# A change to a kernel

A Trainium2 kernel in Tile. Each change is traced through the code before it is run; then its result is given, and at the end why.

## The inputs

From the reference program:

~~~python
D_MODEL = 1024
BATCH = 1
SEQ = 512
DEPTH = 4
N_MIXERS = 4
N_A = (DEPTH + 3) // 4
N_B = (DEPTH + 2) // 4
N_C = (DEPTH + 1) // 4
N_D = DEPTH // 4
A_HEADS = 4
A_DV = D_MODEL // A_HEADS
A_DK = A_DV // 2
A_CHUNK = 64
A_IN = 2 * A_HEADS * A_DK + 2 * A_HEADS * A_DV + 2 * A_HEADS
B_HEAD_DIM = 64
B_Q_HEADS = D_MODEL // B_HEAD_DIM
B_KV_HEADS = B_Q_HEADS // 8
B_WINDOW = 128
B_BLOCK = 128
B_IN = (B_Q_HEADS + 2 * B_KV_HEADS) * B_HEAD_DIM
C_EXPAND = 128
C_HEADS = D_MODEL // C_EXPAND
C_DK = C_EXPAND
C_DV = D_MODEL // C_HEADS
C_CHUNK = 16
C_IN = 2 * C_HEADS * C_DK + 2 * C_HEADS * C_DV
D_HEAD_DIM = 64
D_HEADS = D_MODEL // (2 * D_HEAD_DIM)
D_QBLOCK = 128
D_IN = 3 * D_HEADS * 2 * D_HEAD_DIM
ROPE_THETA = 500000.0
ROT_FRAC = 4
FFN_HIDDEN = -(-8 * D_MODEL // (3 * 256)) * 256
DEEPNORM_ALPHA = (2 * DEPTH) ** 0.25
DEEPNORM_BETA = (8 * DEPTH) ** -0.25
F32 = jnp.float32
kernel_name = "hybrid_interleaved_mlstm_swa_hgrn2_diffattn"
~~~

The reference program's inputs, by name, type and shape:

~~~text
x: float32 [1, 512, 1024]
c: float32 [1, 1024]
positions: int32 [1, 512]
ada_w: float32 [4, 2, 1024, 3072]
ada_b: float32 [4, 2, 3072]
ln_g: float32 [4, 2, 1024]
ln_b: float32 [4, 2, 1024]
mlstm_w_in: float32 [1, 1024, 3080]
mlstm_b_gate: float32 [1, 8]
mlstm_norm: float32 [1, 1024]
mlstm_w_out: float32 [1, 1024, 1024]
swa_w_in: float32 [1, 1024, 1280]
swa_sinks: float32 [1, 16]
swa_w_out: float32 [1, 1024, 1024]
hgrn_w_in: float32 [1, 1024, 4096]
hgrn_lower_bounds: float32 [4, 1024]
hgrn_norm: float32 [1, 1024]
hgrn_w_out: float32 [1, 1024, 1024]
diff_w_in: float32 [1, 1024, 3072]
diff_lambda: float32 [1, 4, 64]
diff_norm: float32 [1, 128]
diff_w_out: float32 [1, 1024, 1024]
ffn_w_in: float32 [4, 1024, 5632]
ffn_w_out: float32 [4, 2816, 1024]
~~~

## The kernel

This version passes the check below. Parts that the changes do not touch are left out, as marked.

~~~python
import math
from contextlib import ExitStack
import numpy as np
import concourse.bass as bass
import concourse.tile as tile
from concourse import mybir
from concourse.masks import make_identity
F32 = mybir.dt.float32
F32R = mybir.dt.float32r
I32 = mybir.dt.int32
U8 = mybir.dt.uint8
AF = mybir.ActivationFunctionType
ALU = mybir.AluOpType
AX = mybir.AxisListType
PSUM = bass.MemoryType.PSUM
P = 128
D = 1024
T = 512
KD = D // P
NTT = T // P
DEPTH = 4
HID = 2816
KF = HID // P
FGROUPS = (7, 8, 7)
FPLAIN = (0, 1, 2, KF - 1)
ALPHA = (2 * DEPTH) ** 0.25
LN_EPS = 1e-5
RMS_EPS = 1e-6
ROPE_THETA = 500000.0
LAM_INIT = 0.8 - 0.6 * math.exp(-0.3 * 3)
NEG = -1e30
START = "a" + "w" + "a" + "a" + 6 * "wwaa" + "wwa" + "w"
class Trunk:
    rate, hold, keep = 1, 0, None
    def __init__(self, ctx, tc, a, out):
        self.tc, self.nc, self.a, self.out = tc, tc.nc, a, out
        pool = lambda name, bufs, **k: ctx.enter_context(tc.tile_pool(name=name, bufs=bufs, **k))
        self.const = pool("const", 1)
        self.state = pool("state", 1)
        self.adap = pool("adap", 2)
        self.lnp = pool("lnp", 1)
        self.sm = pool("sm", 2)
        self.ps = pool("ps", 8, space=PSUM)
        self.raw = pool("raw", 7)
        self.wp = pool("wp", 5)
        self.own = None
        self.todo = []
        self.n = 0
    def nm(self, s):
        self.n += 1
        return f"{s}_{self.n}"
    def pools(self, kind):
        if self.own:
            self.own.close()
        self.own = ExitStack()
        pool = lambda name, bufs: self.own.enter_context(self.tc.tile_pool(name=self.nm(name), bufs=bufs))
        if kind == "ffn":
            self.tf, self.pairs, self.mid = pool("tf", 4), pool("pairs", 4), pool("mid", 7)
        else:
            self.big, self.mid = pool("big", 12), pool("mid", 10)
    def b4(self, shape, dt=F32):
        return self.big.tile(shape, dt, tag="b4", name=self.nm("b4"))
    def b2(self, shape, dt=F32):
        return self.mid.tile(shape, dt, tag="b2", name=self.nm("b2"))
    def small(self, shape, tag="sm", dt=F32, bufs=2):
        return self.sm.tile(shape, dt, tag=tag, name=self.nm(tag), bufs=bufs)
    def bank(self):
        return self.ps.tile([P, T], F32, tag="ps", name=self.nm("ps"))
    def setup(self):
        nc, a, c = self.nc, self.a, self.const
        self.ident = c.tile([P, P], F32, name="ident")
        make_identity(nc, self.ident)
        self.xz = self.state.tile([P, KD, T], F32, name="xz")
        self.hh = self.state.tile([P, KD, T], F32R, name="hh")
        self.hl = self.state.tile([P, KD, T], F32R, name="hl")
        self.S = self.state.tile([P, 2, T], F32, name="S")
        self.cond = c.tile([P, D], F32, name="cond")
        nc.sync.dma_start(self.cond, a["c"].partition_broadcast(P))
        nc.scalar.activation(self.cond, self.cond, AF.Silu)
        self.adab = c.tile([P, 8, 24], F32, name="adab")
        nc.scalar.dma_start(self.adab, a["adab"])
        self.ones = c.tile([P, 1], F32, name="ones")
        nc.vector.memset(self.ones, 1.0)
        self.mhalf = c.tile([P, 8], F32, name="mhalf")
        nc.vector.memset(self.mhalf, -0.5)
    def norm_params(self):
        nc, a, c = self.nc, self.a, self.const
        self.lng = c.tile([P, 8, KD], F32, name="lng")
        nc.sync.dma_start(self.lng, a["lng"])
        self.lnb = c.tile([P, 8, KD], F32, name="lnb")
        nc.sync.dma_start(self.lnb, a["lnb"])
        self.algp = c.tile([P, 8, KD], F32, name="algp")
        nc.gpsimd.tensor_scalar(self.algp, self.lng, ALPHA, None, ALU.mult)
        self.albp = c.tile([P, 8, KD], F32, name="albp")
        nc.gpsimd.tensor_scalar(self.albp, self.lnb, ALPHA, None, ALU.mult)
    def ada_column(self, mod, sub, j):
        w = self.raw.tile([P, D], F32, tag="raw", name=self.nm("raw"))
        self.nc.sync.dma_start(w, self.a["ada_w"][sub, j])
        self.nc.vector.tensor_tensor_reduce(
            w, w, self.cond, 1.0, self.adab[:, sub, j : j + 1], ALU.mult, ALU.add, mod[:, j : j + 1]
        )
    def ada_begin(self, sub, js=range(24)):
        mod = self.adap.tile([P, 32], F32, tag="mod", name=self.nm("mod"), bufs=3)
        self.todo += [(sub, lambda j=j: self.ada_column(mod, sub, j)) for j in js]
        return mod
    def ada_steps(self, n=1):
        for _ in range(min(n, len(self.todo))):
            self.todo.pop(0)[1]()
    def ada_cols(self, tag):
        return self.adap.tile([P, KD], F32, tag=tag, name=self.nm(tag), bufs=2)
    def ada_end(self, sub, mod, g, b):
        gp = self.nc.gpsimd
        self.ada_steps(sum(x[0] == sub for x in self.todo))
        gate, hs, hb = (self.ada_cols(x) for x in ("gate", "hs", "hb"))
        gp.tensor_scalar(gate, mod[:, 16:24], 1.0, None, ALU.add)
        gp.tensor_scalar(hb, mod[:, 8:16], 1.0, None, ALU.add)
        gp.tensor_tensor(hs, hb, g, ALU.mult)
        gp.tensor_tensor(hb, hb, b, ALU.mult)
        gp.tensor_tensor(hb, hb, mod[:, 0:8], ALU.add)
        return hs, hb, gate
    def first_input(self, sub, gate):
        nc, gp, V = self.nc, self.nc.gpsimd, self.nc.vector
        mod = self.ada_begin(sub, ())
        hs = self.ada_cols("hs")
        def load(k):
            for j in (KD + k, k):
                self.ada_column(mod, sub, j)
            nc.sync.dma_start(self.xz[:, k, :], self.a["xT"][:, k, :])
        def finish(k):
            V.tensor_scalar(hs[:, k : k + 1], mod[:, KD + k : KD + k + 1], 1.0, None, ALU.add)
            self.modulate(self.xz[:, k, :], hs, mod, k, slice(0, T), gp)
        load(0)
        yield
        for k in range(KD):
            if k + 1 < KD:
                load(k + 1)
                yield
            finish(k)
            yield
        for k in range(KD):
            z = self.xz[:, k, :]
            gp.tensor_scalar(z, z, ALPHA, 0.0, ALU.mult, ALU.add)
        self.todo += [(sub, lambda j=j: self.ada_column(mod, sub, j)) for j in range(16, 24)]
        self.todo.append((sub, lambda: gp.tensor_scalar(gate, mod[:, 16:24], 1.0, None, ALU.add)))
    def weights(self, src, n, eng=None):
        nc = self.nc
        raw = self.raw.tile([P, D], F32, tag="raw", name=self.nm("raw"))
        dst = raw[:, :n]
        if len(src.shape) == 3:
            dst = dst.rearrange("p (a b) -> p a b", a=src.shape[1])
        nc.sync.dma_start(dst, src)
        hi = self.wp.tile([P, D], F32R, tag="wh", name=self.nm("wh"))
        lo = self.wp.tile([P, D], F32R, tag="wl", name=self.nm("wl"))
        nc.scalar.activation(hi[:, :n], raw[:, :n], AF.Copy)
        (eng or nc.vector).tensor_tensor(lo[:, :n], raw[:, :n], hi[:, :n].bitcast(F32), ALU.subtract)
        if self.hold:
            self.hold -= 1
        else:
            self.ada_steps(self.rate)
        return hi, lo
    def mm3(self, ps, lhs, rhs, start, stop):
        nc = self.nc
        nc.tensor.matmul(ps, lhs[0], rhs[0], start=start, stop=False)
        nc.tensor.matmul(ps, lhs[0], rhs[1], start=False, stop=False)
        nc.tensor.matmul(ps, lhs[1], rhs[0], start=False, stop=stop)
    def split_evac(self, hi, lo, ps):
        nc = self.nc
        nc.scalar.activation(hi, ps, AF.Copy)
        nc.vector.tensor_tensor(lo, ps, hi.bitcast(F32), ALU.subtract)
    def run_all(self, gen):
        for _ in gen:
            pass
    def merge(self, *procs):
        live = [[g, float(tot), 0.0] for g, tot in procs]
        while live:
            p = min(live, key=lambda x: x[2] / x[1])
            try:
                p[2] += next(p[0])
            except StopIteration:
                live.remove(p)
        return
        yield
    def pipeline(self, units, skew):
        for step in range(len(units) + skew[-1]):
            for s in reversed(range(len(skew))):
                i = step - skew[s]
                if 0 <= i < len(units):
                    yield next(units[i])
    def proj_cols(self, srcs, split, done):
        ws = []
        for i, x in enumerate(srcs):
            ws.append(self.weights(x, D, self.nc.gpsimd if split == "k" and i in (1, 3) else None))
            if split == "k":
                yield 0.0
        pss = [self.bank() for _ in ws]
        def mm(ps, w, k, t):
            self.mm3(
                ps[:, t],
                [x[:, k * P : (k + 1) * P] for x in w],
                [self.hh[:, k, t], self.hl[:, k, t]],
                k == 0,
                k == KD - 1,
            )
        if split == "k":
            for k in range(KD):
# ... lines 206 to 221 left out
        pss = [self.bank() for _ in range(n)]
        for k in range(KD):
            w = self.weights(src[k], n * P)
            yield 0.0
            for i, ps in enumerate(pss):
                self.mm3(
                    ps,
                    [x[:, i * P : (i + 1) * P] for x in w],
                    [self.hh[:, k, :], self.hl[:, k, :]],
                    k == 0,
                    k == KD - 1,
                )
            if k + 1 < KD:
                yield 0.0
        done(pss)
        yield 0.65 * n * KD
    def proj_tok(self, src, n, done):
        per = min(KD, D // n)
        ws = [
            self.weights(src[:, c * per : (c + 1) * per, :].rearrange("p k c -> p (k c)"), per * n)
            for c in range(KD // per)
        ]
        for pair in range(2):
            pss = [self.bank(), self.bank()]
            for k in range(KD):
                w = ws[k // per]
                o = (k % per) * n
                for i in range(2):
                    t = slice((2 * pair + i) * P, (2 * pair + i + 1) * P)
                    self.mm3(
                        pss[i][:, :n],
                        [self.hh[:, k, t], self.hl[:, k, t]],
                        [x[:, o : o + n] for x in w],
                        k == 0,
                        k == KD - 1,
                    )
                yield 1.3 * n / 512
            for i in range(2):
                done(2 * pair + i, pss[i])
    def out_proj(self, srcs, per, acts, gate, last):
        nc = self.nc
        n = len(acts)
        def mm(ps, w, o, t):
            for k in range(n):
                self.mm3(
                    ps[:, t],
                    [x[:, o + k * P : o + (k + 1) * P] for x in w],
                    [acts[k][:, 0, t], acts[k][:, 1, t]],
                    k == 0,
                    k == n - 1,
                )
        def fold(ps, d, t, busy=False):
            z = self.xz[:, d, t]
            nc.vector.scalar_tensor_tensor(z, ps[:, t], gate[:, d : d + 1], z, ALU.mult, ALU.add)
            if not last:
                return
            s1, s2 = self.S[:, 0, t], self.S[:, 1, t]
            if d == 0:
                nc.gpsimd.tensor_scalar(s1, z, 1.0, 0.0, ALU.mult, ALU.add)
                nc.scalar.activation(s2, z, AF.Square)
                return
            sq = self.lnp.tile([P, T], F32, tag="h", name=self.nm("sq"), bufs=2)[:, t]
            nc.scalar.activation(sq, z, AF.Square)
            (nc.vector if d == KD - 1 or busy else nc.gpsimd).tensor_tensor(s1, s1, z, ALU.add)
            (nc.vector if d == KD - 1 else nc.gpsimd).tensor_tensor(s2, s2, sq, ALU.add)
        halves = (4 * per) if last else 0
        for d0 in range(0, KD - halves, per):
            w = self.weights(srcs[d0 // per], per * n * P)
            for i in range(per):
                ps = self.bank()
                mm(ps, w, i * n * P, slice(0, T))
                fold(ps, d0 + i, slice(0, T))
                yield 0.65 * n
        if last:
            ds = list(range(KD - halves, KD))
            ws = {d: self.weights(srcs[d // per], per * n * P) for d in ds[::per]}
            for half in range(2):
                t = slice(half * 256, half * 256 + 256)
                for d in ds:
                    ps = self.bank()
                    mm(ps, ws[d - d % per], (d % per) * n * P, t)
                    fold(ps, d, t, half == 1)
                    yield 0.33 * n
                if half == 0:
                    yield "A"
    def layer_norm(self, sub, nxt, half):
        nc = self.nc
        V = nc.vector
        t = slice(half * 256, half * 256 + 256)
        ps = self.bank()
        for x in range(2):
            for b in range(2):
                o = half * 256 + b * P
                nc.tensor.matmul(
                    ps[:, 2 * x + b : 2 * x + b + 1], self.S[:, x, o : o + P], self.ones, start=True, stop=True
                )
        s, v = (
            self.lnp.tile([P, w], F32, tag=x, name=self.nm(x), bufs=2)[:, :2] for x, w in (("lns", 38), ("lnv", 2))
        )
        V.tensor_scalar(s, ps[:, 0:2], 1.0 / D, None, ALU.mult)
        V.tensor_tensor(v, s, s, ALU.mult)
        V.scalar_tensor_tensor(v, ps[:, 2:4], 1.0 / D, v, ALU.mult, ALU.subtract)
        V.tensor_scalar(v, v, 0.0, LN_EPS, ALU.max, ALU.add)
        self.rsqrt(v, 2)
        yield 0.5
        st = self.bank().rearrange("p (a b) -> p a b", a=2)
        for x, col in enumerate((s, v)):
            for b in range(2):
                nc.tensor.matmul(
                    st[:, x, b * P : (b + 1) * P],
                    col[:, b : b + 1].to_broadcast([P, P]),
                    self.ident,
                    start=True,
                    stop=True,
                )
        def center(k):
            z = self.xz[:, k, t]
            V.tensor_tensor(z, z, st[:, 0, :], ALU.subtract)
        for k in range(2):
            center(k)
        for k in range(KD):
            if k + 2 < KD:
                center(k + 2)
            z = self.xz[:, k, t]
            V.tensor_tensor(z, z, st[:, 1, :], ALU.mult)
            if nxt is None:
                o = self.b2([P, 256])
                nc.scalar.activation(
                    o, z, AF.Identity, scale=self.lng[:, sub, k : k + 1], bias=self.lnb[:, sub, k : k + 1]
                )
                nc.sync.dma_start(self.out[k * P : (k + 1) * P, t], o)
            else:
                self.modulate(z, *nxt, k, t)
            yield 0.5 if k == 0 else 0.0
    def residual(self, sub):
        for k in range(KD):
            z = self.xz[:, k, :]
            self.nc.scalar.activation(
                z, z, AF.Identity, scale=self.algp[:, sub, k : k + 1], bias=self.albp[:, sub, k : k + 1]
            )
    def modulate(self, z, hs, hb, k, t, eng=None):
        nc = self.nc
        if self.keep is None:
            h = self.lnp.tile([P, T], F32, tag="h", name=self.nm("h"), bufs=2)[:, t]
        else:
            x = (k // 4, t.start // 256)
            if x not in self.keep:
                self.keep[x] = self.raw.tile([P, 4, 256], F32, tag="raw", name=self.nm("H"))
            h = self.keep[x][:, k % 4, :]
        nc.scalar.activation(
            self.hh[:, k, t], z, AF.Identity, scale=hs[:, k : k + 1], bias=hb[:, k : k + 1]
        )
        nc.gpsimd.tensor_scalar(h, z, hs[:, k : k + 1], hb[:, k : k + 1], ALU.mult, ALU.add)
        (eng or nc.vector).tensor_tensor(self.hl[:, k, t], h, self.hh[:, k, t].bitcast(F32), ALU.subtract)
    def t_forms(self):
        nc, V = self.nc, self.nc.vector
        b11, b12, b21, b22 = (self.keep[x] for x in ((0, 0), (0, 1), (1, 0), (1, 1)))
        V.tensor_tensor(b11, b11, b12, ALU.subtract)
        V.tensor_tensor(b12, b22, b12, ALU.subtract)
        V.scalar_tensor_tensor(b22, b11, -1.0, b22, ALU.mult, ALU.subtract)
        V.scalar_tensor_tensor(b21, b22, -1.0, b21, ALU.mult, ALU.subtract)
        lo, hi = slice(0, 256), slice(256, 512)
        hx = lambda k, t: [x[:, k : k + 4, t] for x in (self.hh, self.hl)]
        forms = {1: hx(0, lo), 2: hx(4, lo), 3: hx(4, hi)}
        for i, r in ((6, b22), (5, b11), (7, b12), (4, b21)):
            f = self.tf.tile([P, 2, 4, 256], F32R, tag="tf", name=self.nm("tf"))
            nc.scalar.activation(f[:, 0], r, AF.Copy)
            V.tensor_tensor(f[:, 1], r, f[:, 0].bitcast(F32), ALU.subtract)
            forms[i] = [f[:, 0], f[:, 1]]
        return forms
    def split(self, raw):
        nc = self.nc
        hi = self.wp.tile([P, D], F32R, tag="wh", name=self.nm("wh"))
        lo = self.wp.tile([P, D], F32R, tag="wl", name=self.nm("wl"))
        nc.scalar.activation(hi, raw, AF.Copy)
        nc.vector.tensor_tensor(lo, raw, hi.bitcast(F32), ALU.subtract)
        return hi, lo
    def pair_tile(self):
        return self.pairs.tile([P, 2, 2, T], F32R, tag="pair", name=self.nm("pair"))
    def strassen(self, src, forms, act):
        nc, V = self.nc, self.nc.vector
        R = [None] * 4
        def load(i):
            R[i] = self.raw.tile([P, D], F32, tag="raw", name=self.nm("raw"))
            nc.sync.dma_start(R[i], src[i])
        def product(ps, w, i, first):
            for j in range(2):
                for k in range(4):
                    c = slice(j * 512 + k * P, j * 512 + k * P + P)
                    m = [x[:, k, :] for x in forms[i]]
                    for a, b in ((0, 0), (0, 1), (1, 0)):
                        nc.tensor.matmul(
                            ps[:, j * 256 : j * 256 + 256],
                            w[a][:, c],
                            m[b],
                            start=first and j == k == a == b == 0,
                            stop=k == 3 and a == 1,
                            skip_group_check=True,
                        )
        def copy(ps):
            x = self.b2([P, T])
            nc.scalar.activation(x, ps, AF.Copy)
            return x
        add = lambda o, x, y: V.tensor_tensor(o, x, y, ALU.add)
        load(0)
        w = self.split(R[0])
        b2 = self.bank()
        product(b2, w, 1, True)
        p1 = copy(b2)
        yield
        load(1)
        w = self.split(R[1])
        b1 = self.bank()
        product(b1, w, 2, True)
        add(p1, b1, p1)
        nc.scalar.activation(p1, p1, AF.Silu)
        yield
        load(2)
        load(3)
        add(R[3], R[3], R[2])
        add(R[0], R[0], R[3])
        w = self.split(R[0])
        product(b2, w, 6, False)
        u2 = copy(b2)
        yield
        w = self.split(R[3])
        b3 = self.bank()
        product(b3, w, 5, True)
        yield
        V.tensor_tensor(R[3], R[0], R[2], ALU.subtract)
        w = self.split(R[3])
        product(b2, w, 7, False)
        u3 = copy(b2)
        add(u3, b3, u3)
        yield
        w = self.split(R[2])
        product(b2, w, 4, False)
        halves = act.rearrange("p a j (h t) -> p a h j t", h=2)
        pair = lambda x: x.rearrange("p (j t) -> p j t", j=2)
        def gated(h, s, up):
            V.scalar_tensor_tensor(s, up, -1.0, s, ALU.mult, ALU.mult)
            nc.scalar.activation(halves[:, 0, h], pair(s), AF.Copy)
            V.tensor_tensor(halves[:, 1, h], pair(s), halves[:, 0, h].bitcast(F32), ALU.subtract)
        gated(0, p1, b2)
        yield
        add(R[1], R[1], R[0])
        w = self.split(R[1])
        product(b3, w, 3, False)
        add(u2, b3, u2)
        nc.scalar.activation(u2, u2, AF.Silu)
        gated(1, u2, u3)
        yield
    def ffn(self, layer, gate):
        nc, a = self.nc, self.a
        def gated(tile, j, pg, pu):
            act = tile[:, :, j, :]
            s = self.b2([P, T])
            nc.scalar.activation(s, pg, AF.Silu)
            nc.vector.tensor_tensor(s, pu, s, ALU.mult)
            nc.scalar.activation(act[:, 0, :], s, AF.Copy)
            nc.vector.tensor_tensor(act[:, 1, :], s, act[:, 0, :].bitcast(F32), ALU.subtract)
        self.rate = 0
        src = lambda i: [a["ffn_in"][layer, i, :, x, :] for x in range(2)]
        first = self.proj_cols(
            src(0) + src(1), "t", lambda ps: (gated(pa, 0, ps[0], ps[1]), gated(pa, 1, ps[2], ps[3]))
        )
        for _ in range(2 * KD):
            yield next(first)
        self.pools("ffn")
        pa, pb = self.pair_tile(), self.pair_tile()
        yield from first
        forms = self.t_forms()
        yield from self.proj_cols(src(2), None, lambda ps: gated(pb, 0, *ps))
        acts = [pa[:, :, 0, :], pa[:, :, 1, :], pb[:, :, 0, :]]
        n = (KF - len(FPLAIN)) // 2
        ends = np.cumsum(FGROUPS)
        j0 = 0
        bank = []
        def last(x):
            w = self.weights(src(3)[x], D)
            ps = self.bank()
            for k in range(KD):
                self.mm3(
                    ps,
                    [y[:, k * P : (k + 1) * P] for y in w],
                    [self.hh[:, k, :], self.hl[:, k, :]],
                    k == 0,
                    k == KD - 1,
                )
            bank.append(ps)
        def begin(i):
            act = self.pair_tile()
            return self.strassen(a["ffn_dp"][layer, i], forms, act), act
        cur = begin(0)
# ... lines 516 to 551 left out
    def out_srcs(self, w, half):
        return [
            w[2 * i : 2 * i + 2, :, half * 512 : half * 512 + 512].rearrange("d p c -> p d c") for i in range(KD // 2)
        ]
    def bcast_rows(self, ap, n, tag):
        t = self.state.tile([P, n], F32, tag=tag, name=self.nm(tag))
        self.nc.sync.dma_start(t, ap.partition_broadcast(P))
        return t
    def transpose_out(self, ytok, n, acts):
        nc = self.nc
        for f in range(n):
            ps = self.bank()
            for tt in range(NTT):
                nc.tensor.transpose(
                    ps[:, tt * P : (tt + 1) * P], ytok[:, tt, f * P : (f + 1) * P], self.ident
                )
            act = self.b4([P, 2, T], F32R)
            self.split_evac(act[:, 0, :], act[:, 1, :], ps)
            acts.append(act)
            yield 0.5
    def rsqrt(self, x, n):
        self.nc.gpsimd.tensor_tensor(x, x, self.mhalf[:, :n], ALU.pow)
    def mlstm(self, layer, gate):
        nc, a = self.nc, self.a
        H, DV, SC = 4, 256, 128.0**-0.5
        gp = nc.gpsimd
        cm = self.causal_min()
        sel = self.const.tile([H, H, P], F32, tag="mcA", name="sel")
        nc.vector.memset(sel, 1.0)
        gp.affine_select(sel, sel, [[-1, H], [0, P]], ALU.is_equal, 0.0, base=0, channel_multiplier=1)
        bg = self.const.tile([P, 1], F32, name="bg")
# ... lines 583 to 585 left out
        def qkdone(qk, pss):
            nc.scalar.activation(qk[:, 0, :], pss[0], AF.Copy)
            nc.scalar.activation(qk[:, 1, :], pss[1], AF.Copy, scale=SC)
        def first(pss):
            hold.append(pss[0])
            for h in range(H - 1):
                qkdone(qks[h], pss[1 + 2 * h : 3 + 2 * h])
            nc.scalar.activation(qks[H - 1][:, 0, :], pss[7], AF.Copy)
        def lastk(pss):
            nc.scalar.activation(qks[H - 1][:, 1, :], pss[0], AF.Copy, scale=SC)
# ... lines 596 to 600 left out
        nM = self.const.tile([H, T], F32, tag="mcB", name="nM")
# ... lines 602 to 620 left out
        def proj(h):
# ... lines 622 to 624 left out
            sw = self.b4([P, NTT, DV])
            nc.gpsimd.memset(v[:, :, DV : DV + 2], 1.0)
            def vodone(tt, ps):
                nc.scalar.activation(v[:, tt, :DV], ps[:, :DV], AF.Copy)
                nc.scalar.activation(sw[:, tt, :], ps[:, DV:], AF.Tanh, scale=0.5)
                nc.vector.scalar_tensor_tensor(
                    sw[:, tt, :], sw[:, tt, :], 1.0, wb[:, h * DV : (h + 1) * DV], ALU.add, ALU.mult
                )
            yield from self.proj_tok(a["m_vo"][h], 2 * DV, vodone)
            res[h] = qks[h], v, sw
        def mix(h):
# ... lines 636 to 638 left out
            A = []
# ... lines 640 to 683 left out
        ust = self.const.tile([P, NTT, 64], F32, tag="mcD", name="ust")
        nc.vector.tensor_copy(ust, pt[:, : NTT * 64].rearrange("p (a b) -> p a b", b=64))
        em = self.const.tile([P, NTT, H], F32, name="em")
# ... lines 687 to 694 left out
    def causal_min(self):
        m = self.const.tile([P, P], F32, tag="mcC", name="cmin")
        self.nc.gpsimd.memset(m, 0.0)
        self.nc.gpsimd.affine_select(m, m, [[1, P]], ALU.is_ge, NEG, base=0, channel_multiplier=-1)
        return m
    def rope_tables(self):
# ... lines 701 to 703 left out
        V = nc.vector
        n8 = NTT * 8
        pos = c.tile([P, NTT], I32, name="pos")
        nc.scalar.dma_start(pos, self.a["pos"])
        posf = c.tile([P, NTT], F32, name="posf")
        V.tensor_copy(posf, pos)
        inv = c.tile([P, 8], F32, name="inv")
# ... lines 711 to 713 left out
        co, sn, nsn = (c.tile([P, NTT, 8], F32, name=x) for x in ("cos", "sin", "nsin"))
# ... lines 715 to 733 left out
    def rope(self, dst, ps, tt, nh):
        nc = self.nc
        nc.scalar.activation(dst, ps, AF.Copy)
        v = lambda x, lo: x.rearrange("p (h d) -> p h d", d=64)[:, :, lo : lo + 8]
        bc = lambda x: x[:, tt, :].unsqueeze(1).to_broadcast([P, nh, 8])
        tmp = self.small([P, 2, nh, 8], "rp")
        for i, (x1, x2, sg) in enumerate(((0, 8, self.nsin), (8, 0, self.sin))):
            o = v(dst, x1)
            nc.vector.tensor_tensor(tmp[:, i], v(ps, x2), bc(sg), ALU.mult)
            nc.vector.tensor_tensor(o, v(ps, x1), bc(self.cos), ALU.mult)
            nc.gpsimd.tensor_tensor(o, o, tmp[:, i], ALU.add)
    def band_mask(self, m, base, window):
        g = self.nc.gpsimd
        n = m.shape[-1]
        g.memset(m, 0.0)
        g.affine_select(m, m, [[-1, n]], ALU.is_ge, NEG, base=base, channel_multiplier=1)
        if window:
            g.affine_select(m, m, [[1, n]], ALU.is_ge, NEG, base=window - 1 - base, channel_multiplier=-1)
    def swa(self, layer, gate):
# ... lines 753 to 758 left out
        mask = self.const.tile([P, 2 * P], F32, tag="mcA", name="swamask")
        self.band_mask(mask, P, P)
        sink = self.const.tile([P, 16], F32, name="sink")
        nc.scalar.dma_start(sink, a["s_sink"].partition_broadcast(P))
        kz = self.b4([P, 2, T])
        gp = nc.gpsimd
        gp.memset(kz, 0.0)
        kv_ = self.b4([P, 2, NTT, P])
# ... lines 767 to 769 left out
        def qdone(tt, ps):
            q = self.b2([P, T])
            self.rope(q, ps, tt, 8)
            qts.append(q)
# ... lines 774 to 787 left out
        def kv(tt, ps):
            self.rope(kt[:, tt, :], ps[:, :P], tt, 2)
            nc.scalar.activation(v[:, tt, :], ps[:, P : 2 * P], AF.Copy)
# ... lines 791 to 837 left out
        def attend(js):
            us = []
            for j in js:
                po = []
                us += [unit(j, tb, po) for tb in range(NTT)]
            yield from self.pipeline(us, (0, 5, 6))
# ... lines 844 to 859 left out
    def diff(self, layer, gate):
# ... lines 861 to 866 left out
        mask = self.const.tile([P, T], F32, tag="mcA", name="difmask")
        self.band_mask(mask, T - P, 0)
        nw = self.const.tile([P, P], F32, tag="mcB", name="difnorm")
        nc.scalar.dma_start(nw, a["d_norm"].partition_broadcast(P))
        nc.gpsimd.tensor_scalar(nw, nw, 1.0 - LAM_INIT, None, ALU.mult)
        lv = self.b2([P, 4, 64])
        nc.scalar.dma_start(lv, a["d_lam"].partition_broadcast(P))
        lp = self.const.tile([P, 2], F32, name="lp")
        coef = self.const.tile([P, 2], F32, name="coef")
# ... lines 876 to 884 left out
        def flip(xs, c):
            ps = self.bank()
            for tt in range(NTT):
                nc.tensor.transpose(ps[:, tt * P : (tt + 1) * P], xs[tt][:, c * P : (c + 1) * P], self.ident)
            return ps
        qks = []
        def qkdone(tt, ps):
            x = self.b2([P, T])
            self.rope(x, ps, tt, 8)
            qks.append(x)
        def proj(g):
# ... lines 896 to 898 left out
            def vdone(tt, ps):
                nc.scalar.activation(v[:, tt, :], ps[:, :256], AF.Copy)
# ... lines 901 to 905 left out
            for j in range(2):
# ... lines 907 to 910 left out
                z = self.b4([P, 2, T])
                nc.gpsimd.memset(z[64:, 0, :], 0.0)
                nc.gpsimd.memset(z[:64, 1, :], 0.0)
                ps = flip(qk, 2 + j)
                for m in range(2):
# ... lines 916 to 921 left out
        def unit(g, j, tb, hd):
# ... lines 923 to 941 left out
            nc.vector.tensor_tensor(su, su, coef, ALU.mult)
            nc.gpsimd.tensor_scalar(pr[0][:, :w], pr[0][:, :w], su[:, 0:1], 0.0, ALU.mult, ALU.add)
            nc.vector.scalar_tensor_tensor(
                pr[0][:, :w], pr[1][:, :w], su[:, 1:2], pr[0][:, :w], ALU.mult, ALU.add
# ... lines 946 to 973 left out
        def attend(g):
            us = []
            for j in range(2):
                hd = []
                us += [unit(g, j, tb, hd) for tb in range(NTT)]
            yield from self.pipeline(us, (0, 3, 4, 6))
# ... lines 980 to 984 left out
    def hgrn(self, layer, gate):
        nc, a, c = self.nc, self.a, self.const
        gp, V = nc.gpsimd, nc.vector
        NH, NL = 8, 7
        begun = self.proj_cols(
# ... lines 990 to 994 left out
        masks = c.tile([P, NL, P], U8, tag="mcB", name="hmasks")
# ... lines 996 to 1007 left out
        lb, oml = (c.tile([P, NH], F32, name=x) for x in ("lb", "oml"))
# ... lines 1009 to 1028 left out
        def qfdone(j, pq, pf):
            KQ, q, f = self.b4([P, 2, T]), self.b2([P, T]), self.b2([P, T])
            o, l = oml[:, j : j + 1], lb[:, j : j + 1]
            nc.scalar.activation(f, pf, AF.Sigmoid)
            nc.scalar.activation(KQ[:, 0, :], pf, AF.Sigmoid, scale=-1.0)
            nc.scalar.activation(q, pq, AF.Copy)
            V.tensor_scalar(f, f, o, l, ALU.mult, ALU.add)
            V.tensor_tensor(KQ[:, 1, :], pq, f, ALU.mult)
            gp.tensor_scalar(KQ[:, 0, :], KQ[:, 0, :], o, 0.0, ALU.mult, ALU.add)
            res[j] = KQ, q, f
        def proj_qf(g):
            for j in (2 * g, 2 * g + 1):
                yield from self.proj_cols(
                    [a["h_qf"][j, x] for x in range(2)], None, lambda ps, j=j: qfdone(j, *ps)
                )
# ... lines 1044 to 1046 left out
            def igdone(tt, ps):
                pv = ps.rearrange("p (x h e) -> p x h e", x=2, h=2)
                nc.scalar.activation(v[:, tt], pv[:, 0], AF.Copy)
                nc.scalar.activation(sg[:, tt], pv[:, 1], AF.Sigmoid)
                V.tensor_tensor(sg[:, tt], sg[:, tt], pv[:, 1], ALU.mult)
                gp.tensor_tensor(
                    sg[:, tt], sg[:, tt], wb[:, g * 256 : (g + 1) * 256].rearrange("p (h e) -> p h e", h=2), ALU.mult
                )
# ... lines 1055 to 1057 left out
        def mix(hd):
            KQ, q, f = res[hd]
            blk = lambda x, b: x[:, b * P : (b + 1) * P]
            K, Q = KQ[:, 0, :], KQ[:, 1, :]
            diag = self.b2([P, NTT, P])
            prod = self.b2([P, T])
            off = self.b4([P, 3, 2 * P])
            ps = self.bank()
            for b in range(NTT):
                nc.tensor.matmul(blk(ps, b), blk(K, b), blk(q, b), start=True, stop=True)
            V.tensor_tensor(
                diag,
                ps.rearrange("p (b t) -> p b t", t=P),
                self.ident.unsqueeze(1).to_broadcast([P, NTT, P]),
                ALU.mult,
            )
            yield 0.5
            B, o = f, 0
            for l in range(NL + 2):
                h = 1 << l
                ps = self.bank()
                ps4 = ps.rearrange("p (b t) -> p b t", t=P)
                if l < NL:
                    if h < 32:
                        for b in range(NTT):
                            nc.tensor.matmul(blk(ps, b), blk(K, b), blk(Q, b), start=True, stop=True)
                    else:
                        for s0 in range(0, P, 2 * h):
                            for b in range(NTT):
                                o = b * P + s0
                                nc.tensor.matmul(
                                    ps[s0 : s0 + h, o + h : o + 2 * h],
                                    K[:, o : o + h],
                                    Q[:, o + h : o + 2 * h],
                                    start=True,
                                    stop=True,
                                )
                    if h < 32:
                        V.copy_predicated(
                            diag, masks[:, l, :].unsqueeze(1).to_broadcast([P, NTT, P]), ps4
                        )
                    else:
                        for s0 in range(0, P, 2 * h):
                            r, c = slice(s0, s0 + h), slice(s0 + h, s0 + 2 * h)
                            nc.scalar.activation(diag[r, :, c], ps4[r, :, c], AF.Copy)
                elif l == NL:
                    for i in range(2):
                        nc.tensor.matmul(blk(ps, i), blk(K, 2 * i), blk(Q, 2 * i + 1), start=True, stop=True)
                    nc.scalar.activation(off[:, 0, :], ps[:, : 2 * P], AF.Copy)
                else:
                    for i in range(2):
                        nc.tensor.matmul(
                            ps[:, i * 256 : i * 256 + 256], blk(K, i), Q[:, 256:], start=True, stop=True
                        )
                    nc.scalar.activation(off[:, 1:, :], ps.rearrange("p (b t) -> p b t", b=2), AF.Copy)
                if l < NL + 1:
                    n = T // (2 * h) if l < NL else 1
                    B2 = B.rearrange("p (b t) -> p b t", t=2)
                    if l < NL:
                        K4, Q4 = (x.rearrange("p (b t h) -> p b t h", t=2, h=h) for x in (K, Q))
                        left, right = K4[:, :, 0, :], Q4[:, :, 1, :]
                        bl, br = B2[:, :, 0:1], B2[:, :, 1:2]
                    else:
                        left, right = blk(K, 0).unsqueeze(1), blk(Q, 3).unsqueeze(1)
                        bl, br = B2[:, 1:2, 0:1], B2[:, 0:1, 1:2]
                    gp.tensor_tensor(left, left, br.to_broadcast([P, n, h]), ALU.mult)
                    V.tensor_tensor(right, right, bl.to_broadcast([P, n, h]), ALU.mult)
                    if l < NL:
                        N = prod[:, o : o + n]
                        (gp if n <= 128 else V).tensor_tensor(N, B2[:, :, 0], B2[:, :, 1], ALU.mult)
                        B, o = N, o + n
                yield 0.5
            while len(res[hd]) < 5:
                yield 0.1
            v, sg = res[hd][3:]
            po = self.bank()
            y = self.b2([P, NTT, P])
            ss = self.small([P, NTT], "ss")
            for tb in range(NTT):
                for sb in range(tb + 1):
                    if sb == tb:
                        A = diag[:, tb, :]
                    elif sb // 2 == tb // 2:
                        A = off[:, 0, (tb // 2) * P : (tb // 2 + 1) * P]
                    else:
                        A = off[:, 1 + sb, (tb - 2) * P : (tb - 1) * P]
                    nc.tensor.matmul(blk(po, tb), A, v[:, sb], start=sb == 0, stop=sb == tb)
                nc.scalar.activation(y[:, tb, :], blk(po, tb), AF.Square, accum_out=ss[:, tb : tb + 1])
            V.tensor_scalar(ss, ss, 1.0 / P, RMS_EPS, ALU.mult, ALU.add)
            self.rsqrt(ss, NTT)
            for tb in range(NTT):
                V.scalar_tensor_tensor(
                    y[:, tb, :], blk(po, tb), ss[:, tb : tb + 1], sg[:, tb], ALU.mult, ALU.mult
                )
            yield 2.2
            yield 0.0
            yield from self.transpose_out(y, 1, acts)
        def then(*gens):
            for x in gens:
                yield from x
        yield from begun
        for g in range(4):
            follow = proj_qf(g + 1) if g < 3 else self.out_proj(self.out_srcs(a["h_out"], 0), 2, acts[:4], gate, False)
            fill = then(proj_ig(g), follow)
            for _ in range(3):
                yield next(fill)
            yield from self.merge((mix(2 * g), 9), (mix(2 * g + 1), 9), (fill, 41.6 - 3.9))
        return self.out_srcs(a["h_out"], 1), 2, acts[4:]
    def run(self, plan):
        self.setup()
        self.pools(plan[0][0])
        subs = [2 * l + (k == "ffn") for k, l in plan]
        gate = self.ada_cols("gate")
        start = self.first_input(subs[0], gate)
        begun = {}
        for i, (kind, layer) in enumerate(plan):
            more = i + 1 < len(plan)
            gate = mods[2] if i else gate
            gen = getattr(self, kind)(layer, gate)
            if i == 0:
                for x in START if kind == "mlstm" else "":
                    self.advance(start if x == "a" else gen, 1)
                self.run_all(start)
                self.norm_params()
            if more:
                s, n = subs[i], subs[i + 1]
                for x in subs[i + 1 : i + (3 if kind == "ffn" else 2)]:
                    if x not in begun:
                        begun[x] = self.ada_begin(x)
            self.rate, self.hold = 2 if kind == "mlstm" else 1, 8 if i else 0
            if i > 0:
                ln = self.layer_norm(subs[i - 1], nxt, 1)
                self.advance(gen, 2)
                self.advance(ln, 1)
                self.advance(gen, 2)
                self.run_all(ln)
                self.residual(subs[i - 1])
            while True:
                try:
                    next(gen)
                except StopIteration as e:
                    srcs, per, acts = e.value
                    break
            if more:
                mods = self.ada_end(n, begun[n], self.lng[:, s, :], self.lnb[:, s, :])
            nxt = mods[:2] if more else None
            self.keep = {} if more and plan[i + 1][0] == "ffn" else None
            out = self.out_proj(srcs, per, acts, gate, True)
            while next(out) != "A":
                pass
            ln = self.layer_norm(subs[i], nxt, 0)
            step = 2 // (KD // (4 * per))
            self.advance(out, step)
            self.advance(ln, 1)
            self.advance(out, step)
            self.merge_now((ln, KD), (out, 4 * per - 2 * step))
        ln = self.layer_norm(subs[-1], None, 1)
        self.run_all(ln)
        self.own.close()
    def advance(self, gen, n):
        for _ in range(n):
            next(gen)
    def merge_now(self, *procs):
        live = [[g, n, 0] for g, n in procs]
        while live:
            p = min(live, key=lambda x: x[2] / max(x[1], 0.5))
            p[2] += 1
            if next(p[0], None) is None:
                live.remove(p)
def host(inputs):
    f = lambda n: np.asarray(inputs[n])
    r = {}
    r["xT"] = f("x")[0].T.reshape(KD, P, T).transpose(1, 0, 2)
    r["c"] = f("c")[0]
    r["pos"] = f("positions")[0].reshape(NTT, P).T
    r["ada_w"] = f("ada_w").reshape(8, D, 24, P).transpose(0, 2, 3, 1)
    r["adab"] = f("ada_b").reshape(8, 24, P).transpose(2, 0, 1)
    r["lng"] = f("ln_g").reshape(8, KD, P).transpose(2, 0, 1)
    r["lnb"] = f("ln_b").reshape(8, KD, P).transpose(2, 0, 1)
    w = f("ffn_w_in").reshape(DEPTH, KD, P, 2, KF, P)
    r["ffn_in"] = w[..., FPLAIN, :].transpose(0, 4, 2, 3, 1, 5).reshape(DEPTH, len(FPLAIN), P, 2, D)
    n = (KF - len(FPLAIN)) // 2
    w = w[..., 3 : 3 + 2 * n, :].reshape(DEPTH, 2, 4, P, 2, n, 2, P).transpose(0, 5, 4, 1, 3, 6, 2, 7)
    w = w.reshape(DEPTH, n, 4, P, D)
    r["ffn_dp"] = w[:, :, [0, 1, 3, 2]]
    w = f("ffn_w_out").reshape(DEPTH, KF, P, KD, P)
    r["ffn_out"] = w.transpose(0, 3, 2, 1, 4).reshape(DEPTH, KD, P, KF * P)
    out_w = lambda w, k: w.reshape(k, P, KD, P).transpose(2, 1, 0, 3).reshape(KD, P, k * P)
    rows = lambda w: w.reshape(KD, P, -1).transpose(1, 0, 2)
    w = f("mlstm_w_in")[0]
    qk = w[:, : 2 * 512].reshape(KD, P, 2, 4, P)
    qk = qk.transpose(3, 2, 0, 1, 4).reshape(8, KD, P, P)
    vo = w[:, 1024:3072].reshape(KD, P, 2, 4, 256)
    r["m_vo"] = vo.transpose(3, 1, 0, 2, 4).reshape(4, P, KD, 512)
    g = np.zeros((D, P), w.dtype)
    g[:, 0:4], g[:, 32:36] = w[:, 3072:3076], w[:, 3076:3080]
    r["m_first"] = np.concatenate([g.reshape(1, KD, P, P), qk[:7]], 0).transpose(1, 2, 0, 3).reshape(KD, P, D)
    r["m_k3"] = qk[7].transpose(1, 0, 2).reshape(P, D)
    bg = np.zeros((P, 1), w.dtype)
    bg[0:4, 0], bg[32:36, 0] = f("mlstm_b_gate")[0, :4], f("mlstm_b_gate")[0, 4:]
    r["m_bg"] = bg
    r["m_norm"] = f("mlstm_norm")[0]
    r["m_out"] = out_w(f("mlstm_w_out")[0], KD)
    perm = np.stack([np.arange(8), np.arange(8) + 8], 1).reshape(-1)
    w = f("swa_w_in")[0]
    q = w[:, :1024].reshape(KD, P, 16, 64)[:, :, perm].reshape(KD, P, 2, 512)
    r["s_q"] = q.transpose(2, 1, 0, 3)
    r["s_kv"] = rows(w[:, 1024:])
    r["s_sink"] = f("swa_sinks")[0][perm]
    r["s_out"] = out_w(f("swa_w_out")[0].reshape(16, 64, D)[perm].reshape(D, D), KD)
    w = f("diff_w_in")[0].reshape(KD, P, 3, 4, 256)
    r["d_qk"] = w[:, :, :2].transpose(3, 1, 0, 2, 4).reshape(4, P, KD, 512)
    r["d_v"] = w[:, :, 2].transpose(2, 1, 0, 3)
    r["d_lam"] = f("diff_lambda")[0]
    r["d_norm"] = f("diff_norm")[0]
    r["d_out"] = out_w(f("diff_w_out")[0], KD)
    w = f("hgrn_w_in")[0].reshape(KD, P, 4, 8, P)
    r["h_qf"] = w[:, :, :2].transpose(3, 2, 1, 0, 4).reshape(8, 2, P, D)
    ig = w[:, :, 2:].reshape(KD, P, 2, 4, 256)
    r["h_ig"] = ig.transpose(3, 1, 0, 2, 4).reshape(4, P, KD, 512)
    r["h_lb"] = f("hgrn_lower_bounds").reshape(DEPTH, 8, P).transpose(2, 0, 1)
    r["h_norm"] = f("hgrn_norm")[0]
    r["h_out"] = out_w(f("hgrn_w_out")[0], KD)
    return {k: np.ascontiguousarray(v) for k, v in r.items()}
PLAN = [(m, l) for l, mix in enumerate(("mlstm", "swa", "hgrn", "diff")) for m in (mix, "ffn")]
def build(tc, args, out, plan):
    with ExitStack() as ctx:
        Trunk(ctx, tc, args, out).run(plan)
def kernel(**inputs):
    import concourse.bacc as bacc
    from concourse.bass_utils import run_bass_kernel_spmd
    nc = bacc.Bacc("TRN2", target_bir_lowering=False, num_devices=1, dynamic_dma_scratch_size=2048)
    arrays, args = {}, {}
    for name, a in host(inputs).items():
        arrays[f"in_{name}"] = a
        args[name] = nc.dram_tensor(f"in_{name}", a.shape, mybir.dt.from_np(a.dtype), kind="ExternalInput").ap()
    out = nc.dram_tensor("out_0", (D, T), F32, kind="ExternalOutput").ap()
    with tile.TileContext(nc) as tc:
        build(tc, args, out, PLAN)
    r = run_bass_kernel_spmd(nc, [arrays], core_ids=[0])
    return np.ascontiguousarray(np.asarray(r.results[0]["out_0"]).T)[None]
~~~

## The check

Each version is built for the chip and then run in the instruction-level simulator with its race detector on. The run must end, and the outputs must be finite and agree with the reference within bounds. A version can fail by a data race, a semaphore race, a deadlock, NaN or inf, wrong values, a read of memory that it has not written, or a refusal by the build. The simulator fills memory that was never written with NaN and refuses most reads of bytes that still belong to an earlier tile. Tile gives a tile its slot at its first write; tiles of one tag take their slots in the order in which the code first writes them, while other ready work may be reordered; a deadlock over slots is found when the kernel is built. The race detector takes semaphore waits and drains, with what follows from them, as order. Queue order serves between TensorE's matmuls and transposes, except in the row-tile case below; on another engine it does not order a compute instruction's write after an earlier compute instruction's read, whatever the distance. It also counts as data races, when nothing orders them, two engines on one PSUM bank and 32-partition quadrant, reads included; two matmuls from different row tiles of one tiling mode into one bank and quadrant; and two Pool instructions in which different Q7 cores both read or both write the same 16 partitions, the cores being counted from each operand's start partition. A wait on an engine's compute instruction covers its earlier compute instructions. Most reads of SBUF or PSUM bytes last written under another tensor's name are refused, padding included.

## Change 1, to the kernel above

~~~diff
--- before.py
+++ after.py
@@ -41,7 +41,7 @@
         self.lnp = pool("lnp", 1)
         self.sm = pool("sm", 2)
         self.ps = pool("ps", 8, space=PSUM)
-        self.raw = pool("raw", 7)
+        self.raw = pool("raw", 5); self.hp = pool("hp", 4)
         self.wp = pool("wp", 5)
         self.own = None
         self.todo = []
@@ -55,9 +55,9 @@
         self.own = ExitStack()
         pool = lambda name, bufs: self.own.enter_context(self.tc.tile_pool(name=self.nm(name), bufs=bufs))
         if kind == "ffn":
-            self.tf, self.pairs, self.mid = pool("tf", 4), pool("pairs", 4), pool("mid", 7)
+            self.tf, self.pairs, self.mid = pool("tf", 4), pool("pairs", 3), pool("mid", 7)
         else:
-            self.big, self.mid = pool("big", 12), pool("mid", 10)
+            self.big, self.mid = pool("big", 10), pool("mid", 10)
     def b4(self, shape, dt=F32):
         return self.big.tile(shape, dt, tag="b4", name=self.nm("b4"))
     def b2(self, shape, dt=F32):
@@ -366,7 +366,7 @@
         else:
             x = (k // 4, t.start // 256)
             if x not in self.keep:
-                self.keep[x] = self.raw.tile([P, 4, 256], F32, tag="raw", name=self.nm("H"))
+                self.keep[x] = self.hp.tile([P, 4, 256], F32, tag="hp", name=self.nm("H"))
             h = self.keep[x][:, k % 4, :]
         nc.scalar.activation(
             self.hh[:, k, t], z, AF.Identity, scale=hs[:, k : k + 1], bias=hb[:, k : k + 1]
~~~

### Trace

1. The diff, hunk by hunk.
   - Pool `raw` goes from 7 slots to 5, and a new pool `hp` with 4 slots is opened for the whole kernel.
   - In `pools`, the ffn pool `pairs` goes from 4 to 3, and the mixer pool `big` goes from 12 to 10.
   - In `modulate`, the kept tiles H (`[P, 4, 256]` F32) move from `raw` tag "raw" to `hp` tag "hp". Shape and indices are unchanged.

2. Space. A `raw` tile is 1024 × 4 = 4096 B per partition, and H is 4 × 256 × 4 = 4096 B.
   - Kernel-wide pools: 7 × 4 = 28 KiB becomes (5 + 4) × 4 = 36 KiB, so +8 KiB.
   - ffn: a pair tile `[P, 2, 2, T]` is 2 × 2 × 512 × 4 = 8 KiB, so one fewer is −8 KiB.
   - Mixer: a `b4` tile `[P, 2, T]` is 4 KiB, so two fewer is at least −8 KiB.
   - The sum does not grow in either phase, so no overflow arises from the diff.

3. Does `hp` hold every H at once? The keys are `(k // 4, t.start // 256)` with k from 0 to 7 and two halves, giving (0,0), (1,0), (0,1), (1,1): four tiles for four slots. The last readers are in `t_forms`, where `forms` 4 to 7 are copied into `tf`. The next ffn sets `self.keep = {}` only after that. Each H is written by the `gpsimd.tensor_scalar` before `hl` or `t_forms` reads it. This place holds.

4. Are 5 `raw` slots enough? Inside `strassen`, `load(0)` to `load(3)` keep R[0..3] live together until `add(R[1], R[1], R[0])` and its split. A `weights` or `ada_column` tile is read out straight after its load, so it adds one: 4 + 1 = 5. If the left-out ffn lines start a second `strassen` before the first ends, the count could exceed 5. Those lines are not printed, so this stays undecided.

5. How many pair tiles must live together in an ffn? `FGROUPS = (7, 8, 7)` counts hidden blocks of 128: 22 = KF. `FPLAIN` has 4 blocks, and n = (22 − 4) // 2 = 9 `strassen` calls give two blocks each.
   - Group 1, 7 blocks: `acts = [pa[:, :, 0, :], pa[:, :, 1, :], pb[:, :, 0, :]]` is 3 blocks in 2 tiles, and two strassen acts bring 4 blocks in 2 tiles. Total 4 tiles.
   - Group 2, 8 blocks: four strassen acts, 4 tiles.
   - Group 3, 7 blocks: three strassen acts and the last plain block, up to 4 tiles.

6. Could a group's first tile be released before its fourth is written? `out_proj.mm` runs `for k in range(n)` over all of `acts` inside one PSUM accumulation, and repeats this for each d from 0 to 7. So even d = 0 needs every act of its group, and d = 7 reads `pa` again. The weight tile fits this grouping: at `per` = 1, 8 × 128 = 1024 columns is exactly D. The calls that hand over the groups are in the left-out ffn lines. The printed group sizes, `ends = np.cumsum(FGROUPS)` and `n = len(acts)` indicate one projection per group.

7. The slots by hand in the first ffn (layer 0). `pa` takes slot 0 at the `gated` write and `pb` takes slot 1. The act of `strassen` 0 takes slot 2 when `gated(0, p1, b2)` writes `halves[:, 0, h]`. The act of `strassen` 1 then asks for a fourth slot at its first write. With 3 slots it must wait for `pa` to be released, and that comes after the group's projection reads `pa`. The projection's accumulation also reads the act of `strassen` 1. Each waits on the other for ever. Group 2 closes the same cycle with four strassen acts, independently of `pb`. Reordering of ready work cannot help, because the d = 7 accumulation, which reads `pa` again, cannot get one of the five `wh` slots before an earlier accumulation ends, and each of them reads the act whose write is unallocated.

8. `big` from 12 to 10. In `hgrn`, at the g = 3 stage, there are earlier `acts`, KQ for the pair of heads, `off` for each, and further tiles in lines left out. `mlstm` holds `qks`, `sw`, `v` and acts. The exact peaks depend on omitted lines of mlstm, mix and proj_ig. A peak of 11 or 12 would give the same class of failure, perhaps already in the first mixer.

9. Order hazards. No semaphore, PSUM bank or engine changes. Slot reuse waits are generated from the tile accesses, so fewer slots add waits and do not remove order. No new race or stale read appears.

10. Weighing. The cycle over `pairs` follows from four tiles needed together against three slots, on every schedule. The `big` and `raw` cuts are possible faults of the same kind. The forecast is a slot deadlock found while the kernel is built, before any value is computed.

Verdict before the run: it deadlocks (chance of passing: 4 in 100).

### Result

The version deadlocked.

~~~text
DeadlockException: Deadlock detected!
Tile difmask_17897 (needed by I-17898, InstMemset from kernel.py::748) is waiting for a slot of tag 'mcA' of pool 'const' (bufs=1); all of that tag's slots are held by swamask_5831.
Tile pair_420_2642 (needed by I-2934, InstActivation from kernel.py::463) is waiting for a slot of tag 'pair' of pool 'pairs_380' (bufs=3); all of that tag's slots are held by pair_382_2383, pair_383_2384, pair_399_2478.
Tile wh_494_3233 (needed by I-3235, InstActivation from kernel.py::154) is waiting for a slot of tag 'wh' of pool 'wp' (bufs=5); all of that tag's slots are held by wh_468_3070, wh_472_3099, wh_476_3128, wh_482_3163, wh_488_3198.
Tile raw_502_3272 (needed by I-3273, InstDMACopy from kernel.py::98) is waiting for a slot of tag 'raw' of pool 'raw' (bufs=5); all of that tag's slots are held by raw_453_2936, raw_459_3003, raw_460_3005, raw_493_3231, raw_499_3266.
If the tiles on a line above must be live at the same time, raise bufs= for their tag or give some of them another tag.
  line 1295, in kernel: with tile.TileContext(nc) as tc:
~~~

## Trying a fix

Step 7 found this: `pair_420` is the act of `strassen` 1, and the 3 `pairs` slots are held by `pair_382` (`pa`), `pair_383` (`pb`) and `pair_399` (`strassen` 0). The fourth slot needs 8 KiB, taken from `raw` here; step 8's `big` cut likely hides the same fault.

~~~diff
--- before.py
+++ after.py
@@ -42,5 +42,5 @@
         self.sm = pool("sm", 2)
         self.ps = pool("ps", 8, space=PSUM)
-        self.raw = pool("raw", 5); self.hp = pool("hp", 4)
+        self.raw = pool("raw", 3); self.hp = pool("hp", 4)
         self.wp = pool("wp", 5)
         self.own = None
@@ -56,7 +56,7 @@
         pool = lambda name, bufs: self.own.enter_context(self.tc.tile_pool(name=self.nm(name), bufs=bufs))
         if kind == "ffn":
-            self.tf, self.pairs, self.mid = pool("tf", 4), pool("pairs", 3), pool("mid", 7)
+            self.tf, self.pairs, self.mid = pool("tf", 4), pool("pairs", 4), pool("mid", 7)
         else:
-            self.big, self.mid = pool("big", 10), pool("mid", 10)
+            self.big, self.mid = pool("big", 12), pool("mid", 10)
     def b4(self, shape, dt=F32):
         return self.big.tile(shape, dt, tag="b4", name=self.nm("b4"))
@@ -403,5 +403,5 @@
         R = [None] * 4
         def load(i):
-            R[i] = self.raw.tile([P, D], F32, tag="raw", name=self.nm("raw"))
+            R[i] = self.hp.tile([P, D], F32, tag="hp", name=self.nm("R"))
             nc.sync.dma_start(R[i], src[i])
         def product(ps, w, i, first):
~~~

`pairs` and `big` regain 4 and 12 slots. With `raw` at 3 and `hp` at 4, the space equals the passing kernel's 28 KiB. R[0..3] reuse the H slots after `t_forms`, filling all four. Overlapped `strassen` calls fit if the next starts once R[3] is split, as the pair numbers 399 and 420 suggest. Three `raw` slots suffice for tiles read out at once, and that many were free beside H. A left-out line holding more is the main risk. Chance of passing: 88 in 100.

The patched version passed the check.

The run confirms that four `pairs` slots suffice beside `raw` at 3 and `hp` at 4. It was not run on a chip. The patch cures the fault for the check. It gives up `hp` as a pool for H alone, and two `raw` slots. Restoring `big` to 12 rests on left-out lines, and so does the overlap count for `R`; neither was tested alone, so whether 10 `big` slots fail is not proven.

## Why change 1 failed

The rule comes from the check: a tile gets its slot at its first write, from the `bufs` slots of its tag. Each of the eight accumulations in `out_proj.mm` (d from 0 to 7) reads every tile in `acts`, and the last of them cannot get one of the five `wh` slots before an earlier one ends, so here none of the tiles can be released before the last is written. The kernel before the change gave `pairs` four slots for the four tiles of a group, which protected these lines.

On a chip. The build stops while the instructions are being ordered, so no program exists and nothing reaches a chip.

The trace in hindsight. The forecast of the trace was right. Step 7 decided it; steps 5 to 7 lean on left-out ffn lines for the group calls, and the named holders support them.

Step 3 says "The next ffn sets `self.keep = {}`". It is `run` that sets it, before the preceding mixer's final projection. The conclusion stands, since `t_forms` is still the last reader of H.

Step 8's doubt about the first mixer is eased: the build reached the first ffn's pairs and lists no `b4` wait. For swa, hgrn and diff, 10 slots stay unsettled, since the patched version runs with 12.

Step 4's count for `raw` at 5 also stays unsettled. The message lists a `raw` wait with five holders too, but the `pair` wait alone stops the build, so that line does not show that five slots fail by themselves. The patched version moves R[0..3] to `hp` and leaves `raw` three slots, so it does not test that count. Step 4 also keeps R[0..3] live too long: R[3] is last read by its second `split`, and R[2] by `split(R[2])`, so only R[0] and R[1] last until `add(R[1], R[1], R[0])`. The peak of four within one call, from `load(3)` on, is right, and the four `hp` slots cover it.

To carry over. When a pool is shrunk to pay for another, count the tiles of its tag that one accumulation reads and that a later accumulation, unable to start before it ends, reads again, and check that the last of them can be first written before any earlier one is released.
